# A change to a kernel

A Trainium2 kernel in raw Bass. Each change is traced through the code before it is run; then its result is given, and at the end why.

## The inputs

From the reference program:

~~~python
D_MODEL = 1024
BATCH = 1
SEQ = 256
DEPTH = 2
N_CONV_LAYERS = DEPTH // 2
N_ATTN_LAYERS = DEPTH - N_CONV_LAYERS
N_HEADS = 8
HEAD_DIM = D_MODEL // (2 * N_HEADS)
V_HEAD_DIM = 2 * HEAD_DIM
CONV_WIDTH = 31
FFN_CONV_WIDTH = 3
D_FF = ((8 * D_MODEL // 3 + 255) // 256) * 256
N_BUCKETS = 32
MAX_DISTANCE = 128
MAX_EXACT = N_BUCKETS // 2
Q_BLOCK = 128
EPS = 1e-6
N_MIXERS = 2
CHUNK = 64
RMS_EPS = 1e-6
RWKV_HEAD = 64
RWKV_HEADS = D_MODEL // RWKV_HEAD
DECAY_LORA = max(32, int(round(1.8 * D_MODEL ** 0.5 / 32)) * 32)
A_LORA = max(32, int(round(1.8 * D_MODEL ** 0.5 / 32)) * 32)
GATE_LORA = max(32, int(round(0.6 * D_MODEL ** 0.8 / 32)) * 32)
GN_EPS = 64e-5
N_SHIFT_MIX = 6
SGU_BLOCK = 128
D_SGU = D_MODEL
SGU_GROUPS = 8
SGU_GROUP_DIM = D_SGU // SGU_GROUPS
LN_EPS = 1e-5
D_FF_2 = -(-8 * D_MODEL // (3 * 256)) * 256
N_A = (DEPTH + 1) // N_MIXERS + (0 if N_MIXERS == 2 else 0)
N_B = DEPTH // N_MIXERS
_drawn_inputs = setup_inputs
def setup_inputs(seed=0):
    out = dict(first_inputs(seed))
    for name, value in second_inputs(seed + 1).items():
        if name != "x":
            out[name + "_2"] = value
    return out
def setup_inputs(seed=0):
    import zlib
    import numpy as np
    out = dict(_drawn_inputs(seed))
    spreads = {}
    factors = {'cm_b1': 2.966, 'rwkv_gn_b_2': 3.584, 'sgu_b_in_2': 4.847, 'sgu_ln_b_2': 8.0}
    for name, (base, spread) in spreads.items():
        noise = np.random.default_rng([zlib.crc32(name.encode()), seed]).standard_normal(out[name].shape)
        drawn = base * np.exp(spread * noise) if base else spread * noise
        out[name] = __import__('jax').numpy.asarray(drawn.astype(out[name].dtype))
    for name, factor in factors.items():
        out[name] = (out[name] * factor).astype(out[name].dtype)
    return out
~~~

## The kernel

This version passes the check below. Parts that the changes do not touch are left out, as marked.

~~~python
from contextlib import ExitStack
import math
import numpy as np
import concourse.bass as bass
from concourse import mybir
F32 = mybir.dt.float32
F32R = mybir.dt.float32r
ALU = mybir.AluOpType
ACT = mybir.ActivationFunctionType
AX_X = mybir.AxisListType.X
ds = bass.ds
P = 128
D = 1024
T = 256
# ... lines 15 to 18 left out
TURNS = 288
WAVES = TURNS // 2
WT = 3
HEADS = 8
HEAD_DIM = 64
# ... lines 24 to 30 left out
LORA = 64
# ... lines 32 to 55 left out
BESIDE_UNITS = {"conv_up": ([1, 1, 1, 1],) * 4, "conv_down": ([2, 1, 1, 0],) * 2, "ffn0_up": ([1, 0, 0, 0],) * (FC // 2),
                "ffn0_down": ([2, 1, 2, 0],) * 4, "att_v": ([1, 1, 1, 1],) * 2, "att_k": ([1, 1, 1, 0],) * 2,
                "att_q": ([1, 1, 1, 0],) * 2, "att_out": ([1, 1, 1, 0], [1, 1, 0, 0])}
LOOPED = "ffn0_up"
# ... lines 60 to 89 left out
COL = {}
# ... lines 91 to 97 left out
CCOL = {}
_at = 0
for _n, _c in CONSTS:
    CCOL[_n] = _at
    _at += _c
NCONST = _at
TABLES = [("of_taps", 2 * TURNS), ("to_waves", 2 * TURNS), ("from_waves", WT * T)]
for _n, _c in TABLES:
    CCOL[_n] = _at
# ... lines 107 to 109 left out
def constants():
# ... lines 111 to 123 left out
    put("eps", np.tile([[EPS, LN_EPS, GN_EPS]], (P, 1)))
# ... lines 125 to 132 left out
    for h in range(2):
        at = h * P + s
        half = np.concatenate([wave(np.cos, at), (-1.0) ** at, -wave(np.sin, at)[:, 1:]], 1)
        out[:, CCOL["to_waves"] + h * TURNS:CCOL["to_waves"] + (h + 1) * TURNS] = half
    at = np.arange(T)[:, None]
# ... lines 138 to 143 left out
def program(nc, w8, w11, wmod, par, con, xin, relb, crow, lora_in, lora_out, sgu_ws, sgu_bs, out):
    scratch = nc.dram_tensor("rel_bias_rows", (HEADS, 384), F32, kind="Internal").ap()
    with ExitStack() as ctx:
        used = {}
        def S(name):
            if name not in used:
                used[name] = ctx.enter_context(nc.semaphore(name))
            return used[name]
# ... lines 152 to 158 left out
        UW = KT_DOWN * P
# ... lines 160 to 164 left out
        X = fixed("X", [P, DC, T])
        par_sb = fixed("par_sb", [P, NPAR])
        con_sb = fixed("con_sb", [P, NCONST])
        root_at = top[0]
        root = fixed("root", [P, 2, T])
# ... lines 170 to 185 left out
        def at(place, name, shape, dt=F32, plus=0):
            return nc.alloc_sbuf_tensor_at(name, shape, dt, offset=arena + (int(place * F) + plus) // 32 * 32)
        Y = at(0, "Y", [P, DC, T])
        SQ = at(1, "SQ", [P, DC, T])
# ... lines 190 to 218 left out
        cL = at(5, "cL", [P, WT, T], F32R, plus=7680)
        wave_re = at(5, "wave_re", [P, TURNS], plus=10752)
        spectrum = at(5, "spectrum", [P, 2, WT * P], plus=11904)
        PH = at(5, "PH", [P, DC, T], F32R)
        PL = at(6, "PL", [P, DC, T], F32R)
        K = at(7, "K", [P, DC, T])
# ... lines 225 to 231 stand in the diff
        aT = at(3, "aT", [P, 2, T], plus=2048)
        O = at(4, "O", [P, HEADS, T])
        H = at(1, "H", [P, DC, T + 1])
        XX = at(0, "XX", [P, DC, T])
        RH2 = at(4, "RH2", [P, DC, T], F32R)
        RL2 = at(5, "RL2", [P, DC, T], F32R)
# ... lines 238 to 258 left out
        BLK, NB, MAT = 32, 4, 2 * RH
# ... lines 260 to 265 left out
        half = 2 * 4 * UW
        VR = nc.alloc_sbuf_tensor_at("VR", [P, 2, D], F32, offset=hi_at)
        Btok = nc.alloc_sbuf_tensor_at("Btok", [P, 2, D], F32, offset=lo_at)
        X32 = nc.alloc_sbuf_tensor_at("X32", [P, MAT, BLK], F32, offset=hi_at + half)
        X64 = (nc.alloc_sbuf_tensor_at("X64a", [P, RH, 2 * BLK], F32, offset=hi_at + half + 4096),
               at(1, "X64b", [P, RH, 2 * BLK], plus=4096))
        Zs = (nc.alloc_sbuf_tensor_at("Zs_a", [P, 2, 4, RN], F32, offset=hi_at + half + 8192),
              nc.alloc_sbuf_tensor_at("Zs_b", [P, 2, 4, RN], F32, offset=hi_at + half))
        Us = (nc.alloc_sbuf_tensor_at("Us_a", [P, 2, 4, RN], F32, offset=lo_at + half + 8192),
              nc.alloc_sbuf_tensor_at("Us_b", [P, 2, 4, RN], F32, offset=hi_at + half + 2048))
        apk = (nc.alloc_sbuf_tensor_at("apk_a", [P, 2, 4, 2 * P], F32, offset=lo_at + half),
# ... lines 277 to 287 left out
        ps01, ps23, ps45 = (ctx.enter_context(nc.psum_tensor(n, [P, 1024], F32)) for n in ("ps01", "ps23", "ps45"))
        PS = [x[:, 512 * n:512 * (n + 1)] for x in (ps01, ps23, ps45) for n in range(2)]
# ... lines 290 to 299 left out
        eps, ln_eps, gn_eps = (con_sb[:, CCOL["eps"] + n:CCOL["eps"] + n + 1] for n in range(3))
        ident, ones, heads_ones = const("ident"), const("ones"), const("heads")
# ... lines 302 to 388 left out
        def _(sp):
# ... lines 390 to 406 left out
            def distance_biases():
                sp.wait_ge(S("bias_rows"), 1)
                sp.dma_start(scratch, xt[0:HEADS].rearrange("p a t -> p (a t)")[:, 0:384]).then_inc(S("rows_stored"), 16)
# ... lines 410 to 412 left out
                sp.dma_start(biasrev[:], skewed).then_inc(S("bias_landed"), 16)
# ... lines 414 to 424 left out
            for m in range(MOD_START):
                load_mod(m, SLOT_OF[m])
                if m == 1:
                    sp.dma_start(con_sb[:, 0:EARLY], con[:, 0:EARLY]).then_inc(con_landed, 16)
# ... lines 429 to 431 left out
                if m == 9:
                    sp.dma_start(of_taps[:].rearrange("p a f -> p (a f)"),
                                 con[:, CCOL["of_taps"]:CCOL["of_taps"] + 2 * TURNS]).then_inc(S("filter_table"), 16)
# ... lines 435 to 437 left out
            def body(name, i):
                for r in range(SLOTS):
# ... lines 440 to 448 left out
                    if name == "conv_up" and isinstance(i, int) and i == 0 and r == SLOTS - 1:
                        sp.dma_start(tables[:], con[:, CCOL["to_waves"]:NTABLES]).then_inc(S("late_landed"), 16)
# ... lines 451 to 453 left out
            for name in NAMES:
                if name == "conv_down":
                    sp.dma_start(con_sb[:, EARLY:NCONST], con[:, EARLY:NCONST]).then_inc(S("late_landed"), 16)
# ... lines 457 to 461 left out
                else:
                    bodies(sp, name, lambda i, last: body(name, i), peel_first=True,
                           peel_all=(name in BESIDE_UNITS and name != LOOPED))
# ... lines 465 to 469 left out
        def _(pe):
# ... lines 471 to 553 left out
            def layer(name, oh, ol, between=None, peel_first=False, fresh=False, after_chunk=None, beside=0, amid=None,
                      peel_all=False, together=False):
                kt, start = TILES[name], START[name]
                down = kt == KT_DOWN
                def body(i, last):
                    both = together and isinstance(i, int) and i == 0
                    if both:
                        two_units(name, oh, ol, fresh, after_chunk, beside)
                        for r in range(2):
                            if between and start:
                                between(i, r)
                    for r in range(2 if both else 0, SLOTS):
                        u = start + 4 * i + r
                        k0 = kt * (r % 2) if down else 0
                        bank = PS[r - r % 2 if down else r]
                        pe.wait_ge(lo_made, u + 1)
                        if not (fresh and isinstance(i, int) and i == 0):
                            wait(pe, evac_done, u - 3)
                        elif r == 0:
                            pe.wait_ge(evac_done, start)
                        for k in range(kt):
                            if r == 0 or (down and r == 1):
                                pe.wait_ge(S("hidden_split") if down else operand_ready, ready_at[name] + k0 + k + 1)
                            w = slice(k * P, (k + 1) * P)
                            first = k == 0 and (not down or r % 2 == 0)
                            final = k == kt - 1 and (not down or r % 2 == 1)
                            pe.matmul(bank[:, 0:T], lo[:, r, w], oh[:, k0 + k], start=first, stop=False)
                            pe.matmul(bank[:, 0:T], hi[:, r, w], ol[:, k0 + k], start=False, stop=False)
                            ins = pe.matmul(bank[:, 0:T], hi[:, r, w], oh[:, k0 + k], start=False, stop=final)
                            if amid and k == kt // 2 - 1:
                                amid(i, r)
                            if after_chunk and isinstance(i, int) and i == 0 and r < 3:
                                after_chunk(r, k)
                            if beside and isinstance(i, int) and i == 0 and r == 0 and k < kt - 1:
                                keep_busy(1, 7, beside)
                        ins.then_inc(mm_done, 1)
                        if between:
                            between(i, r)
                bodies(pe, name, body, peel_first=together or peel_first, peel_all=peel_all)
# ... lines 593 to 596 left out
            def spread_inverse(key, x):
                pe.wait_ge(S("inverse_made"), INVERSES[key])
                for h in range(2):
                    ins = pe.matmul(SPREAD[:, x * T + h * P:x * T + (h + 1) * P], tok[:, x, 2 + h:3 + h].to_broadcast([P, P]),
                                    ident, start=True, stop=True)
# ... lines 602 to 623 left out
            def out_layer(name, oh, ol, n, then, between=None, after_chunk=None):
# ... lines 625 to 639 left out
                token_sums(0, SQ[:, DC - 1], False, True).then_inc(S("ystat_done"), 1)
# ... lines 641 to 661 left out
            layer("conv_up", OH, OL, between_conv_units, amid=amid_conv_unit, peel_all=True, together=True)
            def bias_rows(i, r):
                if i == 0 and r == 1:
                    pe.wait_ge(S("late_landed"), 64)
                    pe.matmul(PS[7][0:HEADS, 0:384], small[0:32, 16:24], con_sb[0:32, CCOL["bucket"]:CCOL["bucket"] + 384],
# ... lines 667 to 684 left out
            for c in range(DC):
                pe.wait_ge(S("centred_sq"), c + 1)
                ins = pe.matmul(PS[6][:, 0:T], ones, SQ[:, c], start=(c == 0), stop=(c == DC - 1))
# ... lines 688 to 698 left out
            def transposes(count, src, banks, base):
                for g in range(count):
                    if g >= len(banks):
                        pe.wait_ge(S("turned_copied"), base + g - len(banks) + 1)
                    for q in range(4):
                        ins = pe.transpose(PS[banks[g % len(banks)]][:, q * P:(q + 1) * P], src(g, q), ident)
                    ins.then_inc(S("turned"), 1)
            pe.wait_ge(evac_done, START["att_k"])
            transposes(4, lambda g, q: V[:, 4 * (g % 2) + q, (g // 2) * P:(g // 2 + 1) * P], (4, 5, 6, 7), 0)
            layer("att_q", PH, PL)
            pe.wait_ge(evac_done, START["att_out"])
            pe.wait_ge(S("turned_copied"), 4)
            pe.matmul(PS[5][:, 0:2], ones, small[:, 2:4], start=True, stop=True).then_inc(S("lam_sum"), 1)
            NA = 2 * HEADS
            def scores(n):
# ... lines 714 to 726 stand in the diff
                if n + 1 < NA:
                    scores(n + 1)
                if 1 <= n <= NA:
                    m = n - 1
                    pe.wait_ge(S("att_probs"), m + 1)
                    if m == 1:
                        pe.wait_ge(S("lam_ready"), 1)
                    wait(pe, S("aT_copied"), m - 1)
                    for kb in range(m % 2 + 1):
                        ins = pe.transpose(PS[4 + m % 2][:, kb * P:(kb + 1) * P], aa[:, m % 2, kb * P:(kb + 1) * P], ident)
                    ins.then_inc(S("aT_done"), 1)
                if n >= 2:
                    m = n - 2
                    pe.wait_ge(S("aT_copied"), m + 1)
                    wait(pe, S("o_copied"), m - 1)
                    for kb in range(m % 2 + 1):
# ... lines 743 to 753 stand in the diff
                wait(pe, S("o_normed"), c - 2)
                pe.matmul(PS[5 + c % 3][:, 0:T], ident[:, c:c + 1].to_broadcast([P, P]), inv[:, 0],
                          start=True, stop=True).then_inc(S("o_spread"), 1)
            out_layer("att_out", OH, OL, 2, 6)
            norm(3, 7)
# ... lines 759 to 767 left out
            def half_sums(dst, src, c):
                w = CCOL["half_row"] + 14 - 2 * c
                return pe.matmul(dst, con_sb[:, w:w + RH], src, start=(c == 0), stop=(c == DC - 1))
            def spread_halves(dst, head_rows, rows, c):
                return pe.matmul(dst, head_rows[:, c * P:(c + 1) * P], rows, start=True, stop=True)
            def kk_sum(c):
                pe.wait_ge(S("kksq_ready"), c + 1)
                half_sums(PS[4][0:RH, 0:T], (root, inv)[c % 2][:, 0], c).then_inc(S("kk_summed"), 1)
# ... lines 776 to 797 left out
            for j in range(3 * DC):
                bank = PS[5 + j % 3]
                wait(pe, S("lora2_used"), j - 2)
                if j < 2 * DC:
                    c, b = j // 2, j % 2
                    rows = slice(LORA * b, LORA * (b + 1))
                    pe.wait_ge(S("lora1_used"), b + 1)
                    ins = pe.matmul(bank[:, 0:T], l2[rows, 0, c * P:(c + 1) * P], root[rows, 0], start=True, stop=True)
                else:
                    c = j - 2 * DC
                    pe.wait_ge(S("lora1_used"), 4)
                    pe.matmul(bank[:, 0:T], l2[:, 1, c * P:(c + 1) * P], root[:, 1], start=True, stop=False)
# ... lines 810 to 820 left out
            def diagonal_products(half_of):
                for odd in range(2):
                    wait(pe, S("dg_made"), 4 * half_of + 2 * odd)
                    for q in range(4):
                        for j in range(NB):
                            for tb, b in ((0, 2 * half_of + odd), (1, 2 * half_of + 1 - odd)):
                                rows, c, blk = rows_of(b), 4 * half_of + q, slice(BLK * j, BLK * (j + 1))
# ... lines 828 to 866 left out
            def gram(tb, g, qs, even_k, odd_k, even_b, odd_b):
                to = (g, even_k, even_b), (g + 1, odd_k, odd_b)
                for q in qs:
                    n = q - qs[0]
                    for b, pk, pb in to:
                        rows, tok, c = rows_of(b), slice(tb * P, (tb + 1) * P), 4 * (b // 2) + q
                        pe.matmul(PS[pk[n // 2]][:, (n % 2) * T:(n % 2 + 1) * T], Kt_[rows, c, tok],
                                  AR[rows, c, tb].rearrange("p a t -> p (a t)"), start=True, stop=True)
                    for b, pk, pb in to:
                        rows, tok, c = rows_of(b), slice(tb * P, (tb + 1) * P), 4 * (b // 2) + q
# ... lines 877 to 1076 left out
        def _(act):
            def weights_hi(name, i, r, kt):
# ... lines 1079 to 1082 left out
                act.activation(hi[:, s, 0:kt * P], raw[:, s, 0:kt * P], ACT.Copy).then_inc(hi_made, 1)
# ... lines 1084 to 1086 left out
            def layer(name, evacuate, peel_first=False, hold=False, peel_all=False, made=0, third=False):
                start, kt, nxt = START[name], TILES[name], next_tiles(name)
                def body(i, last):
                    for r in range(SLOTS):
                        if isinstance(i, int) and i == 0 and r < made:
                            pass
                        elif not (last and r >= LEAD):
                            weights_hi(name, i, r, kt)
                        elif nxt and not hold:
                            weights_hi(name, i, r, nxt)
                        if third and last and r == SLOTS - 1:
                            weights_hi(name, i, SLOTS, nxt)
                        evacuate(i, r, start + 4 * i + r)
                bodies(act, name, body, peel_first=peel_first or start == 0 or made > 0, peel_last=(nxt != kt or start == 0 or third),
                       peel_all=peel_all)
            def copy_out(dst, func=ACT.Copy, b=None, scale=1.0):
                def evacuate(i, r, u):
                    act.wait_ge(mm_done, u + 1)
                    c = 4 * i + r
                    o = dst[:].rearrange("p c t -> p (c t)")[:, ds(T * c, T)]
                    if b is None:
                        ins = act.activation(o, PS[r][:, 0:T], func, scale=scale)
                    else:
                        ins = act.activation(o, PS[r][:, 0:T], func, bias=par_sb[:, ds(COL[b[0]] + b[1] + c, 1)])
                    ins.then_inc(evac_done, 1)
                return evacuate
# ... lines 1113 to 1137 left out
            def take_root(dst, sums, mean, e, summed, count, done):
                act.wait_ge(summed, count)
                act.activation(dst, sums, ACT.Sqrt, scale=mean, bias=e).then_inc(done, 1)
            def scaled_hi(n, gain):
                for c in range(0, DC, 2):
                    for k in (c, c + 1):
                        wait_x(act, n - 1, k)
                        act.activation(OH[:, k], X[:, k], ACT.Copy, scale=gain(k)).then_inc(S("oh_ready"), 1)
# ... lines 1146 to 1150 left out
            def x_root(n):
                for c in range(0, DC, 2):
                    if n:
                        wait_x(act, n - 1, c + 1)
                    act.activation(SQ[:, c:c + 2], X[:, c:c + 2], ACT.Square).then_inc(S("xsq_ready"), 2)
# ... lines 1156 to 1172 left out
            def conv_ffn_up(name, l):
                def evacuate(i, r, u):
# ... lines 1175 to 1180 left out
                    act.activation(tmp[:, kind, q], PS[r][:, 0:T], ACT.Identity, scale=flatpar[:, ds(w, 1)],
                                   bias=flatpar[:, ds(b, 1)]).then_inc(S("tap2_made"), 1)
# ... lines 1183 to 1199 left out
            act.activation(cond[:], ps23[:], ACT.Silu).then_inc(S("cond_ready"), 1)
# ... lines 1201 to 1205 left out
            act.activation(tapsT[0:TAPS].rearrange("p c n -> p (c n)"), ps01[0:TAPS], ACT.Copy).then_inc(S("dft_hi"), 1)
            act.preload_act_table(ACT.Sigmoid)
            for c in range(DC):
                act.wait_ge(S("dft_summed"), SUMMED["filter", c])
                both = (ps01 if c % 2 else ps23)[:].rearrange("p (a n) -> p a n", a=2)[:, :, 0:TURNS]
                act.activation(filters[:, c], both, ACT.Copy).then_inc(S("dft_hi"), 1)
                if c in (1, 2):
                    act.wait_ge(raw_landed[c - 1], 16)
                    act.activation(hi[:, c - 1, 0:KT * P], raw[:, c - 1, 0:KT * P], ACT.Copy).then_inc(hi_made, 1)
            norm(0, [(OH, 0, 0)])
            def gated_hi(c):
# ... lines 1217 to 1219 left out
                act.activation(utH[:, c % 2].rearrange("p h n -> p (h n)"), PS[4][:, 0:T], ACT.Copy).then_inc(S("dft_hi"), 1)
# ... lines 1221 to 1226 left out
            def conv_out(c):
                act.wait_ge(S("dft_summed"), SUMMED["from", c])
                act.activation(cv[:, c], PS[7][:, 0:T], ACT.Identity, bias=col("cm_dwb", c)).then_inc(S("cv_ready"), 1)
            def conv_up(i, r, u):
# ... lines 1231 to 1239 left out
                act.activation(tmp[:, 0, r // 2], PS[r][:, 0:T], ACT.Sigmoid,
                               bias=par_sb[:, ds(COL["cm_b1"] + DC + c, 1)]).then_inc(S("glu_gate"), 1)
                if c == 0:
                    act.wait_ge(S("late_landed"), 32)
                    act.activation(dH[:].rearrange("p h f -> p (h f)"), tables[:, 0:2 * TURNS], ACT.Copy).then_inc(S("dft_hi"), 1)
                if c == 1:
                    act.activation(cH[:].rearrange("p k t -> p (k t)"), tables[:, 2 * TURNS:], ACT.Copy).then_inc(S("dft_hi"), 1)
                if c >= 2:
                    conv_out(c - 2)
            layer("conv_up", conv_up, peel_all=True)
# ... lines 1250 to 1255 left out
            for c in range(DC):
                act.wait_ge(S("centred"), c + 1)
                act.activation(SQ[:, c], cv[:, c], ACT.Square).then_inc(S("centred_sq"), 1)
            take_root(root[:, 0], PS[6][:, 0:T], 1 / D, eps, S("channel_var"), 1, S("stage_root"))
            act.preload_act_table(ACT.Silu)
            for c in range(DC + 1):
                if c < DC:
                    act.wait_ge(S("cv_scaled"), c + 1)
                    act.activation(Y[:, c], cv[:, c], ACT.Silu, bias=col("cm_ln_b", c)).then_inc(S("cv_silu"), 1)
                if c:
                    act.wait_ge(S("cv_silu"), c)
                    act.activation(OH[:, c - 1], Y[:, c - 1], ACT.Copy).then_inc(S("oh_ready"), 1)
# ... lines 1268 to 1280 left out
            def query_hi(c):
                act.wait_ge(S("ht_ready"), 2 * DC + c + 1)
                act.activation(PH[:, c], HT[:, c], ACT.Identity, bias=mods[:, 48 + c:49 + c]).then_inc(S("oh_ready"), 1)
            def queries_hi(i, r, u):
                if 4 * i + r:
                    query_hi(4 * i + r - 1)
# ... lines 1287 to 1293 stand in the diff
            for n in range(NA + 2):
                if n < NA:
                    nk, s = P * (n % 2 + 1), n % 2
# ... lines 1297 to 1303 stand in the diff
                    m = n - 1
                    nk = P * (m % 2 + 1)
                    act.wait_ge(S("aT_done"), m + 1)
                    wait(act, S("pv_done"), m - 1)
                    act.activation(aT[:, m % 2, 0:nk], PS[4 + m % 2][:, 0:nk], ACT.Copy).then_inc(S("aT_copied"), 1)
                if n >= 2:
                    m = n - 2
                    act.wait_ge(S("pv_done"), m + 1)
                    act.activation(O[:, m // 2, (m % 2) * P:(m % 2 + 1) * P], PS[6 + m % 2][:, 0:P], ACT.Copy
                                   ).then_inc(S("o_copied"), 1)
# ... lines 1314 to 1320 stand in the diff
            layer("att_out", with_square(2, False, own_gain(2)))
            residual(2)
            early_weights("att_out", 2)
            norm(3, [(OH, 48 + 24, 3 * DC)])
            conv_ffn_up("ffn1_up", 1)
            layer("ffn1_down", with_square(3, True, own_gain(3)))
# ... lines 1327 to 1329 left out
            def mixed_hi(n, dst, chunks):
                for c in chunks:
                    act.wait_ge(S("xt_ready"), DC * n + c + 1)
                    act.activation(dst[:, c], xt[:, c % 4], ACT.Copy).then_inc(S("xh_ready"), 1)
            mixed_hi(0, OH, range(DC))
            def keys_out(i, r, u):
# ... lines 1336 to 1338 left out
                act.activation((root, inv)[k % 2][:, 0], PS[r][:, 0:T], ACT.Square, scale=col("k_k", k)
                               ).then_inc(S("kksq_ready"), 1)
                act.activation(K_[:, k], PS[r][:, 0:T], ACT.Copy).then_inc(evac_done, 1)
# ... lines 1342 to 1346 left out
            act.activation(root[0:LORA, 0], PS[0][0:LORA, 0:T], ACT.Tanh).then_inc(S("lora1_used"), 1)
            act.wait_ge(S("lora1_done"), 2)
            act.activation(root[LORA:P, 0], PS[1][LORA:P, 0:T], ACT.Copy).then_inc(S("lora1_used"), 1)
# ... lines 1350 to 1352 left out
            act.activation(root[:, 1], PS[2][:, 0:T], ACT.Sigmoid).then_inc(S("lora1_used"), 1)
            act.wait_ge(S("lora1_done"), 4)
            act.activation(inv[:, 0], PS[3][:, 0:T], ACT.Sigmoid).then_inc(S("lora1_used"), 1)
            for j in range(3 * DC):
                act.wait_ge(S("lora2_done"), j + 1)
                src = PS[5 + j % 3][:, 0:T]
                if j == 2 * DC:
                    act.activation(inv[0:RH, 1], PS[4][0:RH, 0:T], ACT.Sqrt).then_inc(S("stage_root"), 1)
                    act.preload_act_table(ACT.Exp)
                if j >= 2 * DC:
                    ins = act.activation(G_[:, j - 2 * DC], src, ACT.Copy)
                elif j % 2 == 0:
                    ins = act.activation(W_[:, j // 2], src, ACT.Sigmoid, bias=col("w0", j // 2))
                else:
                    ins = act.activation(A_[:, j // 2], src, ACT.Sigmoid, bias=col("a0", j // 2))
                ins.then_inc(S("lora2_used"), 1)
            def decays(i, r, u):
                k = 4 * i + r
                if k < 2:
                    for g in (2 * k, 2 * k + 1):
                        act.wait_ge(S("cum_ready"), g + 1)
                        act.activation(E1[:, 4 * g:4 * g + 4], cum[:, 4 * g:4 * g + 4], ACT.Exp, scale=-KAPPA
                                       ).then_inc(S("e1_ready"), 1)
                        act.wait_ge(S("e1_ready"), g + 1)
                        act.activation(E2[:, 4 * g:4 * g + 4], cum[:, 4 * g:4 * g + 4], ACT.Exp, scale=KAPPA
# ... lines 1378 to 1387 left out
            def at_copy(n):
                act.wait_ge(S("at_done"), n + 1)
                act.activation(flat(AT[:, 4 * n:4 * n + 4]), PS[6 + n % 2][:, :], ACT.Copy).then_inc(S("at_copied"), 1)
# ... lines 1391 to 1399 left out
            for g in range(8):
                act.wait_ge(S("rwt_done"), g + 1)
                dst = (VR if g < 4 else Btok)[:, (g % 4) // 2, (g % 2) * 512:(g % 2 + 1) * 512]
                act.activation(dst, PS[g % 4][:, :], ACT.Copy).then_inc(S("rwt_copied"), 1)
            def blocks_of(bank, rows, width):
                return bank[rows, :].rearrange("p (n w) -> p n w", w=width)
            def place_diagonal(b):
                rows = slice(BLK * b, BLK * (b + 1))
                act.activation(TT[rows, :, rows], TTd[rows], ACT.Copy).then_inc(S("diag_placed"), 1)
            act.wait_ge(S("tm_made"), 1)
            act.activation(Tm[BLK:2 * BLK, :, BLK:], Tm[BLK:2 * BLK, :, 0:BLK], ACT.Copy).then_inc(S("level_by_act"), 1)
# ... lines 1411 to 1445 left out
            def y_copy(k):
                tb, g = PAIRS[k]
                act.wait_ge(S("yc_done"), k + 1)
                act.activation(Yc[:, 2 * g:2 * g + 4, tb * P:(tb + 1) * P],
                               bank_of(k)[:, :].rearrange("p (q t) -> p q t", q=4), ACT.Copy).then_inc(S("yc_copied"), 1)
# ... lines 1451 to 1455 left out
            for c in range(4):
                act.activation(G2[:, c], G_[:, c], ACT.Copy, scale=col("gn_w", c)).then_inc(S("g_scaled"), 1)
            z_copy(2)
            for c in range(4, DC):
                act.activation(G2[:, c], G_[:, c], ACT.Copy, scale=col("gn_w", c)).then_inc(S("g_scaled"), 1)
# ... lines 1461 to 1471 left out
            for p in range(DC // 2):
                act.wait_ge(S("yg_ready"), p + 1)
                act.activation(OH[:, 2 * p:2 * p + 2], Yc[:, 2 * p:2 * p + 2], ACT.Copy).then_inc(S("oh_ready"), 2)
# ... lines 1475 to 1495 left out
            def gate_norm(i, r, u):
                k = 4 * i + r
                gelu_out(Us_, DC, k)
                if k in (1, 2):
                    for c in range(4 * (k - 1), 4 * (k - 1) + 4):
                        act.wait_ge(S("centred"), DC + c + 1)
                        act.activation(SQ[:, c], Vs_[:, c], ACT.Square).then_inc(S("centred_sq"), 1)
                if k == 3:
                    take_root(tok[:, 0, 0:2], token_sum[:, :, 0], 1 / D, ln_eps, S("channel_var"), 2, S("stage_root"))
                if k in (4, 5):
                    for c in range(4 * (k - 4), 4 * (k - 4) + 4):
                        act.wait_ge(S("v_scaled"), c + 1)
                        act.activation(Vs_[:, c], Vs_[:, c], ACT.Identity, bias=col("sgu_ln_b", c)).then_inc(S("vn_ready"), 1)
                if k == 6:
                    for g in range(4):
                        act.wait_ge(S("turned"), g + 7)
                        act.activation(VNT[:, g // 2, 4 * (g % 2):4 * (g % 2) + 4].rearrange("p g c -> p (g c)"),
                                       PS[4 + g][:, :], ACT.Copy).then_inc(S("turned_copied"), 1)
            layer("sgu_u", gate_norm, peel_first=True, peel_all=True)
            for c in range(DC):
                act.wait_ge(S("us_ready"), c + 1)
                act.activation(OH[:, c], Us_[:, c], ACT.Copy).then_inc(S("oh_ready"), 1)
# ... lines 1518 to 1525 left out
        def _(dve):
            chain = Chain(dve, S("dve_chain"))
            stt = dve.scalar_tensor_tensor
# ... lines 1529 to 1540 left out
            def layer(name, evacuate=None, peel_all=False, peel_first=False, hold=False, ahead=None, made=0, last_riders=True, third=False):
                start, kt, nxt = START[name], TILES[name], next_tiles(name)
                def body(i, last):
                    for r in range(SLOTS):
                        if ahead:
                            ahead(i, r)
                        if isinstance(i, int) and i == 0 and r < made:
                            pass
                        elif not (last and r >= LEAD):
                            weights_lo(name, i, r, kt)
                        elif nxt and not hold:
                            weights_lo(name, i, r, nxt)
                        if third and last and r == SLOTS - 1:
                            weights_lo(name, i, SLOTS, nxt)
                        if evacuate:
                            evacuate(i, r, start + 4 * i + r)
                        for m, s, landed in riders(name, i, r) if last_riders or not (last and r == SLOTS - 1) else ():
                            mod_unit(m, s, landed)
                if peel_all:
                    for i in range(COUNT[name] // SLOTS):
                        body(i, i == COUNT[name] // SLOTS - 1)
                else:
                    bodies(dve, name, body, peel_first=peel_first or made > 0, peel_last=(nxt != kt or third))
# ... lines 1564 to 1571 left out
            def residual(n, next_gain=None):
                token_inverse(0, S("yroot_ready"), n + 1)
                wait_spread(("y", n))
                def scale(c, m=2):
# ... lines 1576 to 1750 left out
            def rows_out(i, r, u):
                if 4 * i + r == 2:
                    dve.wait_ge(S("rows_done"), 1)
                    dve.tensor_tensor(xt[0:HEADS].rearrange("p a t -> p (a t)")[:, 0:384], PS[7][0:HEADS, 0:384],
                                      con_sb[0:HEADS, CCOL["future"]:CCOL["future"] + 384], ALU.add).then_inc(S("bias_rows"), 1)
# ... lines 1756 to 1766 left out
            def conv_ffn_up(name, l):
                units0 = 2 * FC * l
                def evacuate(i, r, u):
# ... lines 1770 to 1774 left out
                    stt(out=t[:, 1:], in0=PS[r][:, 0:T - 1], scalar=par_sb[:, ds(w + 2 * FC, 1)], in1=t[:, 1:],
                        op0=ALU.mult, op1=ALU.add).then_inc(S("tap1_made"), 1)
                    dve.wait_ge(S("tap1_made"), unit + 1)
                    stt(out=t[:, 2:], in0=PS[r][:, 0:T - 2], scalar=par_sb[:, ds(w, 1)], in1=t[:, 2:],
# ... lines 1779 to 1803 left out
            layer("ffn0_down", peel_all=True)
# ... lines 1805 to 1807 left out
            def normed_out(dst, k):
                dve.wait_ge(mm_done, START["att_v" if dst is V else "att_k"] + k + 1)
# ... lines 1810 to 1817 left out
            layer("att_v", values_out, peel_all=True)
            def queries_input(i, r, u):
                c = 4 * i + r
                normed_out(K, c)
                stt(out=HT[:, c], in0=X[:, c], scalar=ngain[:, 2, c:c + 1], in1=inv[:, 1], op0=ALU.mult, op1=ALU.mult
# ... lines 1823 to 1825 left out
            layer("att_k", queries_input, peel_all=True)
            for c in (DC - 2, DC - 1):
                low_part(HT, PH, PL, c, 48)
            for g in range(4):
                dve.wait_ge(S("turned"), g + 1)
                dve.tensor_copy(VT[:, g // 2, (g % 2) * 512:(g % 2 + 1) * 512], PS[4 + g][:, :]
# ... lines 1832 to 1839 stand in the diff
            dve.tensor_scalar(small[:, 7:8], small[:, 6:7], -LAMBDA_INIT, None, ALU.add).then_inc(S("lam_ready"), 1)
            dve.wait_ge(S("lam_ready"), 1)
            neg_lam = small[:, 7:8]
            NA = 2 * HEADS
            rs = small[:, 24:28]
            for n in range(NA + 1):
                if n < NA:
                    h, qb, s = n // 2, n % 2, n % 2
                    nk = P * (qb + 1)
# ... lines 1849 to 1855 stand in the diff
                    nk = P * (s + 1)
                    dve.wait_ge(S("att_exp"), 2 * m + 2)
                    chain.link(dve.reciprocal(rs[:, 2 * s:2 * s + 2], small[:, 12 + 2 * s:14 + 2 * s]))
                    wait(dve, S("aT_done"), m - 1)
                    chain.link(dve.tensor_scalar(aa[:, s, 0:nk], pr[:, s, 1, 0:nk], rs[:, 2 * s + 1:2 * s + 2], neg_lam,
# ... lines 1861 to 1866 stand in the diff
            gate_gain(2, 5 * DC)
            scale_gain(3, 6 * DC)
            dve.wait_ge(S("stage_root"), 2)
            dve.reciprocal(inv[0:HEADS, 0], root[0:HEADS, 0]).then_inc(S("oinv_ready"), 1)
            for c in range(DC + 2):
                if c < DC:
                    dve.wait_ge(S("o_spread"), c + 1)
                    stt(out=O[:, c], in0=O[:, c], scalar=small[:, 0:1], in1=PS[5 + c % 3][:, 0:T], op0=ALU.mult, op1=ALU.mult
# ... lines 1875 to 1877 left out
            layer("att_out", peel_all=True)
# ... lines 1879 to 1889 left out
            def mixed(dst, j, c, sem):
                stt(out=dst, in0=XX[:, c], scalar=col("mix", DC * j + c), in1=H[:, c, 1:], op0=ALU.mult, op1=ALU.add
# ... lines 1892 to 1895 left out
            def mixed_lo(n, h, l, c):
                dve.wait_ge(S("xh_ready"), DC * n + c + 1)
                dve.tensor_tensor(l[:, c], xt[:, c % 4], h[:, c].bitcast(F32), ALU.subtract).then_inc(operand_ready, 1)
            wait_spread(("x", 4))
            for p in range(DC // 2 + 1):
                c = 2 * p
                if c < DC:
                    for k in (c, c + 1):
                        stt(out=H[:, k, 1:], in0=X[:, k], scalar=col("norm_g2", k), in1=spread(1), op0=ALU.mult, op1=ALU.mult
# ... lines 1905 to 1908 left out
                    dve.tensor_tensor(XX[:, c:c + 2], H[:, c:c + 2, 0:T], H[:, c:c + 2, 1:], ALU.subtract
# ... lines 1910 to 1952 left out
            dve.wait_ge(S("stage_root"), 3)
# ... lines 1954 to 2034 left out
            both = con_sb[:, CCOL["before"]:CCOL["before"] + 2 * P].unsqueeze(1).to_broadcast([P, 2, 2 * P])
# ... lines 2036 to 2046 left out
            def half_masks(h):
                for b in range(2):
# ... lines 2049 to 2052 left out
                    dve.tensor_tensor(apb[0][:, b, two], PS[5 + 2 * b][:, 0:T].rearrange("p (q t) -> p q t", q=2),
                                      const("upto").unsqueeze(1).to_broadcast([P, 2, P]), ALU.mult).then_inc(S("apb_made"), 1)
            def state_out(k):
# ... lines 2056 to 2058 left out
                for b in (g, g + 1):
                    rows, first = rows_of(b), head(b, 0)
# ... lines 2061 to 2067 left out
            def level_copy(to, bank, rows, width):
                dve.tensor_copy(to, blocks_of(bank, rows, width)).then_inc(S("level_by_dve"), 1)
# ... lines 2070 to 2110 left out
            for g in range(4):
                dve.wait_ge(S("gnsum_done"), g + 1)
                y = Yc[:, 2 * g:2 * g + 2].rearrange("p c t -> p (c t)")
                stt(out=y, in0=PS[g][:, :], scalar=-1 / RN, in1=y, op0=ALU.mult, op1=ALU.add).then_inc(S("gn_centred"), 1)
# ... lines 2115 to 2122 left out
            dve.wait_ge(S("stage_root"), 4)
            dve.reciprocal(products[0:RH], root[0:RH, 0]).then_inc(S("gninv_ready"), 1)
# ... lines 2125 to 2158 left out
            for g in range(2):
                dve.wait_ge(S("turned"), g + 5)
# ... lines 2161 to 2181 left out
            for g in range(DC):
                dve.wait_ge(S("spatial_done"), g + 1)
                t = xt[:, g % 2].rearrange("p (n i) -> p n i", n=2)
                dve.tensor_tensor(t, PS[6 + g % 2][:, 0:T].rearrange("p (n i) -> p n i", n=2),
                                  bsb[:, g].unsqueeze(1).to_broadcast([P, 2, P]), ALU.add).then_inc(S("sgu_used"), 1)
# ... lines 2187 to 2197 left out
        def _(pool):
            def add_up(n):
                for c in range(1, DC - 1):
                    pool.wait_ge(S("ysq_ready"), DC * n + c + 1)
                    wait(pool, S("sq_added"), (DC - 2) * (n - 1) + c - 1)
                    pool.tensor_tensor(SQ[:, 0], SQ[:, 0], SQ[:, c], ALU.add).then_inc(S("sq_added"), 1)
# ... lines 2204 to 2222 left out
            def make_head_rows(dst):
                n = dst.shape[0]
                pool.tensor_copy(dst.rearrange("p (h i) -> p h i", h=RH),
                                 ident[0:n, 0:RH].unsqueeze(2).to_broadcast([n, RH, RN])).then_inc(S("head_rows_made"), 1)
# ... lines 2227 to 2320 left out
~~~

## The check

Each version is built for the chip and then run in the instruction-level simulator with its race detector on. The run must end, and the outputs must be finite and agree with the reference within bounds. A version can fail by a data race, a semaphore race, a deadlock, NaN or inf, wrong values, a read of memory that it has not written, or a refusal by the build. The simulator fills memory that was never written with NaN and refuses most reads of bytes that still belong to an earlier tile.

## Change 1, to the kernel above

~~~diff
--- before.py
+++ after.py
@@ -225,7 +225,9 @@
         Q = at(8, "Q", [P, DC, T])
         V = at(9, "V", [P, DC, T])
         VT = at(10, "VT", [P, 2, D])
-        bias = at(11, "bias", [P, HEADS, T])
+        bias = at(11, "bias", [P, HEADS, T], F32R)
+        bias_lo = at(9, "bias_lo", [P, HEADS, T], F32R)
+        identR = at(2, "identR", [P, P], F32R)
         biasrev = at(12, "biasrev", [P, HEADS, T])
         pr = at(2, "pr", [P, 2, 2, T], plus=4096)
         aa = at(3, "aa", [P, 2, T])
@@ -714,13 +716,21 @@
                 h, qb = n // 2, n % 2
                 nk = P * (qb + 1)
                 wait(pe, S("att_exp"), 2 * n - 2)
+                if h == HEADS // 2 and qb == 0:
+                    pe.wait_ge(S("att_scaled"), 2)
+                both = PS[2 * (n % 2)][:, 0:2 * nk].rearrange("p (c k) -> p c k", c=2)
+                for part in (bias, bias_lo):
+                    pe.matmul(both, identR[:], part[:, h, T - nk:T].unsqueeze(1).to_broadcast([P, 2, nk]),
+                              start=(part is bias), stop=False)
                 for c in range(2):
                     rows = slice(HEAD_DIM * c, HEAD_DIM * (c + 1))
-                    pe.matmul(PS[2 * (n % 2) + c][:, 0:nk], Q[rows, h, qb * P:(qb + 1) * P], K[rows, h, 0:nk],
-                              start=True, stop=False)
-                for c in range(2):
-                    ins = pe.matmul(PS[2 * (n % 2) + c][:, 0:nk], ident, bias[:, h, T - nk:T], start=False, stop=True)
+                    ins = pe.matmul(PS[2 * (n % 2)][:, c * nk:(c + 1) * nk], Q[rows, h, qb * P:(qb + 1) * P], K[rows, h, 0:nk],
+                                    start=False, stop=True)
                 ins.then_inc(S("att_scores"), 1)
+            def head_sum(c):
+                pe.wait_ge(S("osq_ready"), c + 1)
+                w = CCOL["whole_row"] + 7 - c
+                return pe.matmul(PS[1][0:HEADS, 0:T], con_sb[:, w:w + HEADS], SQ[:, c], start=(c == 0), stop=(c == HEADS - 1))
             pe.wait_ge(S("att_scaled"), 1)
             scores(0)
             for n in range(NA + 2):
@@ -743,11 +753,9 @@
                         ins = pe.matmul(PS[6 + m % 2][:, 0:P], VT[:, kb, (m // 2) * P:(m // 2 + 1) * P],
                                         aT[:, m % 2, kb * P:(kb + 1) * P], start=(kb == 0), stop=(kb == m % 2))
                     ins.then_inc(S("pv_done"), 1)
-            for c in range(HEADS):
-                pe.wait_ge(S("osq_ready"), c + 1)
-                w = CCOL["whole_row"] + 7 - c
-                ins = pe.matmul(PS[0][0:HEADS, 0:T], con_sb[:, w:w + HEADS], SQ[:, c], start=(c == 0), stop=(c == HEADS - 1))
-            ins.then_inc(S("ostat_done"), 1)
+                if n >= 5 and n % 2:
+                    head_sum((n - 5) // 2)
+            head_sum(HEADS - 1).then_inc(S("ostat_done"), 1)
             keep_busy(4, 7)
             pe.wait_ge(S("oinv_ready"), 1)
             for c in range(HEADS):
@@ -1287,7 +1295,15 @@
             layer("att_k", queries_hi, peel_first=True)
             query_hi(DC - 1)
             act.wait_ge(evac_done, START["att_q"])
-            layer("att_q", copy_out(Q, scale=-HEAD_DIM ** -0.5))
+            queries_out = copy_out(Q, scale=-HEAD_DIM ** -0.5)
+            def queries_and_biases(i, r, u):
+                queries_out(i, r, u)
+                if 4 * i + r == 5:
+                    act.wait_ge(S("bias_landed"), 16)
+                    act.wait_ge(S("turned"), 4)
+                    act.activation(identR[:], ident, ACT.Copy).then_inc(S("bias_hi"), 1)
+                    act.activation(bias[:], biasrev[:, :, ::-1], ACT.Copy, scale=-1.0).then_inc(S("bias_hi"), 1)
+            layer("att_q", queries_and_biases, peel_all=True)
             act.wait_ge(S("lam_sum"), 1)
             act.activation(small[:, 4:6], PS[5][:, 0:2], ACT.Exp).then_inc(S("lam_exp"), 1)
             NA = 2 * HEADS
@@ -1297,7 +1313,7 @@
                     act.wait_ge(S("att_negmax"), n + 1)
                     wait(act, S("att_probs"), n - 1)
                     for c in range(2):
-                        act.activation(pr[:, s, c, 0:nk], PS[2 * s + c][:, 0:nk], ACT.Exp, scale=-1.0,
+                        act.activation(pr[:, s, c, 0:nk], PS[2 * s][:, c * nk:(c + 1) * nk], ACT.Exp, scale=-1.0,
                                        bias=small[:, 8 + 2 * s + c:9 + 2 * s + c],
                                        accum_out=small[:, 12 + 2 * s + c:13 + 2 * s + c]).then_inc(S("att_exp"), 1)
                 if 1 <= n <= NA:
@@ -1314,7 +1330,7 @@
                     if m % 2:
                         act.wait_ge(S("o_copied"), m + 1)
                         act.activation(SQ[:, m // 2], O[:, m // 2], ACT.Square).then_inc(S("osq_ready"), 1)
-            take_root(root[0:HEADS, 0], PS[0][0:HEADS, 0:T], 1 / P, eps[0:HEADS], S("ostat_done"), 1, S("stage_root"))
+            take_root(root[0:HEADS, 0], PS[1][0:HEADS, 0:T], 1 / P, eps[0:HEADS], S("ostat_done"), 1, S("stage_root"))
             for c in range(DC):
                 act.wait_ge(S("o_normed"), c + 1)
                 act.activation(OH[:, c], O[:, c], ACT.Copy).then_inc(S("oh_ready"), 1)
@@ -1832,8 +1848,12 @@
                                 ).then_inc(S("turned_copied"), 1)
             def turn_bias(i, r, u):
                 if 4 * i + r == COUNT["att_q"] - 1:
-                    dve.wait_ge(S("bias_landed"), 16)
-                    dve.tensor_scalar(bias[:], biasrev[:, :, ::-1], -1.0, None, ALU.mult).then_inc(S("att_scaled"), 1)
+                    bias_rest(0)
+            def bias_rest(half):
+                four = slice(HEADS // 2 * half, HEADS // 2 * (half + 1))
+                dve.wait_ge(S("bias_hi"), 2)
+                stt(out=bias_lo[:, four], in0=biasrev[:, four, ::-1], scalar=-1.0, in1=bias[:, four].bitcast(F32),
+                    op0=ALU.mult, op1=ALU.subtract).then_inc(S("att_scaled"), 1)
             layer("att_q", turn_bias, peel_all=True)
             dve.wait_ge(S("lam_exp"), 1)
             chain.link(dve.tensor_tensor(small[:, 6:7], small[:, 5:6], small[:, 4:5], ALU.subtract))
@@ -1849,7 +1869,7 @@
                     wait(dve, S("att_exp"), 2 * n - 2)
                     dve.wait_ge(S("att_scores"), n + 1)
                     dve.tensor_reduce(small[:, 8 + 2 * s:10 + 2 * s],
-                                      (ps01, ps23)[s][:, :].rearrange("p (c n) -> p c n", c=2)[:, :, 0:nk], AX_X, ALU.min
+                                      PS[2 * s][:, 0:2 * nk].rearrange("p (c n) -> p c n", c=2), AX_X, ALU.min
                                       ).then_inc(S("att_negmax"), 1)
                 if n >= 1:
                     m, s = n - 1, (n - 1) % 2
@@ -1861,6 +1881,8 @@
                                                  ALU.mult, ALU.mult))
                     stt(out=aa[:, s, 0:nk], in0=pr[:, s, 0, 0:nk], scalar=rs[:, 2 * s:2 * s + 1], in1=aa[:, s, 0:nk],
                         op0=ALU.mult, op1=ALU.add).then_inc(S("att_probs"), 1)
+                if n == 2:
+                    bias_rest(1)
             chain.link(dve.tensor_scalar(small[:, 0:1], col("subln_g"), 1.0 - LAMBDA_INIT, None, ALU.mult))
             for name in ("att_v", "att_k", "att_q"):
                 next_modulation(name)
~~~

### Trace

1. The diff, in order.
 - Allocations: `bias` (place 11) becomes F32R; `bias_lo` (place 9, 8 KiB, same place as `V`) and `identR` (place 2, 512 B) are new.
 - PE `scores`: both components `c` now go to one bank, `PS[2 * (n % 2)]`. Two F32R bias matmuls come first, the two Q·K matmuls second; a wait on `att_scaled` 2 is added at head 4.
 - PE `head_sum`: the head sums move to `PS[1]` and into the loop for odd n ≥ 5.
 - ACT: at att_q unit 5 it writes `identR` and `bias` and increments `bias_hi` twice; att_q gets `peel_all`.
 - ACT: the exp reads `PS[2*s]` at columns `c*nk`; `take_root` reads `PS[1]`.
 - DVE: `bias_rest(0)` replaces the bias copy, `bias_rest(1)` runs after n == 2, and `tensor_reduce` reads one bank.

2. Does `bias_lo` overwrite `V` while the transposes still read it? PE transposes of `V` end with `.then_inc(S("turned"), 1)`, four in all. ACT does `act.wait_ge(S("turned"), 4)` before either `bias_hi` increment. DVE does `dve.wait_ge(S("bias_hi"), 2)` before it writes `bias_lo`. DVE's own writes of `V` precede. The chain closes it.

3. Is `bias` written earlier than its place allows? The old write stood at DVE unit 7, the new one at ACT unit 5. `queries_out` has by then waited `mm_done` for att_q unit 5, and PE started att_q only after all eight `operand_ready` counts, so every att_q operand had been made. The rest of places 2 and 11 is in lines left out; the printed lines show no live reader there. `pr` starts at place 2 plus 4096 bytes and `identR` ends at 512, so these two do not meet if a place is the 8192 bytes of `[P, DC, T]`.

4. Who writes the new operands first? `identR` and `bias` are written under F32R names by ACT, and `bias_lo` by DVE under F32R. PE waits `att_scaled` 1, which DVE posts after `bias_hi` 2, so `identR` and heads 0–3 are written. `bias_lo` heads 4–7 come from `bias_rest(1)`. The first scores call with h = 4, qb = 0 is `scores(8)`, issued at PE n = 7; it waits `att_scaled` 2. All four bias reads are covered.

5. Can that wait deadlock? DVE reaches `bias_rest(1)` at its n = 2, needing `att_scores` 3, `att_exp` 4 and `aT_done` at most 1 or so. PE posts `att_scores` 3 at its n = 1, long before n = 7. No cycle forms. ACT at unit 5 waits `turned` 4, which PE posts before att_q begins, and `bias_landed`, a DMA issued earlier. Those end as well.

6. Values: with bias_hi = round(-b), `bias_lo` = -b - bias_hi, so the sum restores the bias closely. `both` has 2·nk columns: 256 at qb = 0, 512 at qb = 1, which is exactly one 2 KiB bank. The first bias matmul has `start=True` over all columns, and the rest accumulate. The Trainium skill's PSUM page says first_mm clears the whole bank's bits on the quadrants written, and there is only one such matmul per group, so neither component loses its bits.

7. Head sums. n = 5, 7, ..., 17 give c = 0..6, then `head_sum(7)`. At n = 5 PE waits `osq_ready` 1; ACT posts it at its n = 3 after `pv_done` 2, posted by PE at n = 3. At n = 17 the value 7 comes from m = 13, ACT n = 15. Bank 1 is no longer used for scores, so the open group from n = 5 to the end is not disturbed. The one-bank reuse for scores is guarded by `att_exp` 2n-2: `scores(2)` waits 2, both exps of n = 0. This holds.

8. Now the two Q·K matmuls of one `scores`. `rows = slice(HEAD_DIM * c, HEAD_DIM * (c + 1))` gives partitions 0–63 for c = 0 and 64–127 for c = 1. The operands start at partitions 0 and 64, so these are two different row tiles. Before, c = 0 wrote `PS[2 * (n % 2) + 0]` and c = 1 `PS[2 * (n % 2) + 1]`, two banks. Now, n = 0: c = 0 writes bank 0 columns 0–127, c = 1 bank 0 columns 128–255, back to back, on all four quadrants. n = 1: bank 2 columns 0–255 and 256–511. n = 15: bank 2 again.

9. Does queue order keep the two apart? The skill's TensorE page says matmuls on differing row groups run concurrently, starting about 4 ns apart, although they complete in order. The PSUM page says different row tiles cannot access the same bank at the same time, that software must order them, and that two such writes of one tiling mode into one bank × quadrant raise `PSUM_COLLISION`. Between the two matmuls there is no wait; the only increment, `att_scores`, is on the second. The bias matmuls use all 128 rows and stand in front of both, not between them.

10. Does the surrounding code confirm the rule? `gram` alternates `rows_of(b)` and sends even and odd blocks to `pk[n // 2]` of separate banks, with four different bank arguments for successive matmuls. The lora2 loop alternates rows 0–63 and 64–127 and rotates `PS[5 + j % 3]`. The printed code keeps adjacent row tiles in separate banks; the changed `scores` does not.

11. Remaining spots: ACT's exp reads columns `c * nk` matching the writes, the reduce rearranges `0:2 * nk` to (2, nk), and DVE's read precedes ACT's through `att_negmax`, so the engines do not meet in one bank. `take_root` waits `ostat_done` and reads `PS[1]`.

12. Weighing. Dataflow, counts and values hold where printed. The one fault found is two row tiles writing one PSUM bank with nothing ordering them, on the first `scores(0)` and on every later call. The forecast is a PSUM bank conflict reported as a race; the remaining doubt is whether the detector treats two TensorE writes from different row tiles as conflicting.

Verdict before the run: it fails with a data race (chance of passing: 27 in 100).

### Result

The version failed with a data race.

~~~text
PsumBankConflict: PSUM bank conflict (core 0): PE WRITE(ps01) and the earlier PE WRITE(ps01) both use PSUM bank 0, partitions 0-31, and nothing orders them: the earlier instruction is PE instruction #3083 and engine PE is only synchronized with PE instructions through #3079. PSUM collision: two Tensor Engine matmuls from different row tiles (stationary operands at SBUF partitions 0 and 64, tiling mode 64x128) write the same PSUM bank quadrant (partitions 0-127 and 0-127) without ordering. The PE array runs different row tiles of one tiling mode concurrently; on trn2 this is NRT error 1004 (PSUM_COLLISION) at 4 or more fp32 columns per matmul and silently wrong sums at 1-2 columns.
Prior Instruction I-3109 :  PE Matmult out=[dt.float32@ps01_set:[[1024, 128], [1, 128]]] in=[dt.float32@K_101_set:[[2048, 64], [1, 128]], dt.float32@Q_102_set:[[2048, 64], [1, 128]]] start_tensor_calc=False stop_tensor_calc=True tile_size=(64, 128) tile_position=(0, 0) 
Current Instruction I-3110 :  PE Matmult out=[dt.float32@ps01_set+128:[[1024, 128], [1, 128]]] in=[dt.float32@K_101_set+131072:[[2048, 64], [1, 128]], dt.float32@Q_102_set+131072:[[2048, 64], [1, 128]]] start_tensor_calc=False stop_tensor_calc=True tile_size=(64, 128) tile_position=(64, 0)  update:S[att_scores]++1
~~~

## Trying a fix

Steps 8 and 9 found this. I-3109 and I-3110 are the Q·K matmuls of `scores(0)`, row tiles 0 and 64, both into `ps01`; prior #3083 lies beyond synchronized #3079. A completion wait between them keeps the one-bank layout, and bank 1 for `head_sum`.

~~~diff
--- before.py
+++ after.py
@@ -725,7 +725,8 @@
                 for c in range(2):
                     rows = slice(HEAD_DIM * c, HEAD_DIM * (c + 1))
-                    ins = pe.matmul(PS[2 * (n % 2)][:, c * nk:(c + 1) * nk], Q[rows, h, qb * P:(qb + 1) * P], K[rows, h, 0:nk],
-                                    start=False, stop=True)
-                ins.then_inc(S("att_scores"), 1)
+                    pe.matmul(PS[2 * (n % 2)][:, c * nk:(c + 1) * nk], Q[rows, h, qb * P:(qb + 1) * P], K[rows, h, 0:nk],
+                              start=False, stop=True).then_inc(S("att_scores"), 1)
+                    if c == 0:
+                        pe.wait_ge(S("att_scores"), 2 * n + 1)
             def head_sum(c):
                 pe.wait_ge(S("osq_ready"), c + 1)
@@ -1868,5 +1869,5 @@
                     nk = P * (qb + 1)
                     wait(dve, S("att_exp"), 2 * n - 2)
-                    dve.wait_ge(S("att_scores"), n + 1)
+                    dve.wait_ge(S("att_scores"), 2 * n + 2)
                     dve.tensor_reduce(small[:, 8 + 2 * s:10 + 2 * s],
                                       PS[2 * s][:, 0:2 * nk].rearrange("p (c n) -> p c n", c=2), AX_X, ALU.min
~~~

Each `scores(n)` now posts `att_scores` twice. PE waits for 2n + 1 before the second row tile, and DVE waits for 2n + 2, so both components are complete before the reduce. PE waits only on its own issued matmul, so no cycle forms. No semaphore is added. The next use of the bank is already behind `att_exp`. The remaining risks are a left-out use of `att_scores` and a later fault over the early writes of `identR`, `bias` or `bias_lo`. Chance of passing: 83 in 100.

The patched version stopped with an error in the simulator.

~~~text
RuntimeError: I-3111: start=False matmul into ps01 outside an open accumulation group in that PSUM bank (none started, already stopped, or the data belongs to another group): missing start=True?
~~~

### A second try, on top of the first

The first fault is gone: the completion wait now orders the row tiles. The error is another one, which it hid and which the change itself brought. I-3111 is the second Q·K matmul of `scores(0)`, c = 1, with start=False into `ps01`. The group opens at the `bias` matmul, `start=(part is bias)`, over all 2·nk columns; `bias_lo` keeps it open. Then c = 0 carries `stop=True`, although it writes only columns 0–127. The message names the open group per bank, so this stop closes it for columns 128–255 too, and c = 1 finds none. Before the change each component had its own bank and its own last matmul. A repair that keeps the one-bank layout can put the stop on the group's last matmul alone; a second start would clear the bank's written bits. `head_sum` already stops only at c = HEADS - 1.

~~~diff
--- before.py
+++ after.py
@@ -726,5 +726,5 @@
                     rows = slice(HEAD_DIM * c, HEAD_DIM * (c + 1))
                     pe.matmul(PS[2 * (n % 2)][:, c * nk:(c + 1) * nk], Q[rows, h, qb * P:(qb + 1) * P], K[rows, h, 0:nk],
-                              start=False, stop=True).then_inc(S("att_scores"), 1)
+                              start=False, stop=(c == 1)).then_inc(S("att_scores"), 1)
                     if c == 0:
                         pe.wait_ge(S("att_scores"), 2 * n + 1)
~~~

With `stop=(c == 1)` each group has one start, at `bias`, and one stop, at its last matmul, so c = 1 accumulates inside the open group. The wait on `att_scores` stays and keeps the row tiles apart. DVE waits for 2n + 2, after the stop, so no reader meets an open group. The risk left is that the stop names only the second half of the columns, or that a later use of `bias_lo` or `PS[1]` hides a further fault. Chance of passing: 84 in 100.

The patched version passed the check.

The last run confirms both parts together: the completion wait between the row tiles, and one stop on the last matmul. The in-loop head sums in `PS[1]` passed too. The patched version was not run on a chip. It cures the fault and keeps the one-bank layout; it gives up the overlap of the two Q·K matmuls. The printed code shows no other place to mend.

## Why change 1 failed

The deciding rule is on the Trainium skill's PSUM page and in the first message: software must order different row tiles of one tiling mode that write one bank and quadrant. Before the change, the two Q·K matmuls had separate banks, and that alone protected them, since nothing waited between them.

The second fault falls under a rule of the simulator, as the message puts it: a matmul with start=False, like the second Q·K matmul here, needs an accumulation group still open in its bank. Before the change each bank's group was closed by its own `ident` matmul.

A chip would be harmed by the first fault: the page gives error 1004 at 4 or more columns, measured on trn2. By the same page a stop has no observable effect on hardware, so the second fault is one that the simulator refuses.

The trace in hindsight. The forecast was right. Steps 8 and 9 decided it. The result settles step 12's doubt: the detector does treat two TensorE writes from different row tiles as conflicting.

One sentence of step 3 is false: PE does not start att_q only after all eight `operand_ready` counts, because `layer` waits for one count per k inside unit 0. All eight are waited for by the end of unit 0, so the step's conclusion for unit 5 still holds.

Step 6 checked where the group starts but not where it stops, and the second fault lay there. Steps 3 and 10 lean on left-out lines: the other users of places 2 and 11, and the definition of `rows_of` and the bank lists given to `gram`.

The patched version keeps `bias_lo`, `identR`, the `att_scaled` 2 wait, `bias_rest`, the single start and the in-loop head sums. It passed, which supports steps 2 to 7 in the simulator, save the sentence named above.

To carry over. When a change moves matmul outputs into a shared PSUM bank, compare the start partitions of the operands of neighbouring matmuls: two row tiles of one tiling (here partitions 0 and 64) that write the same 32-partition quadrant of one bank need a completion wait or an explicit drain between them, even at disjoint columns; separate banks need none. Then check that the merged group has one start and that its stop is on its last matmul.
